# A change to a kernel

A Trainium2 kernel in Tile for eight cores. Each change is traced through the code before it is run; then its result is given, and at the end why.

## The inputs

From the reference program:

~~~python
D_MODEL = 1024
BATCH = 1
SEQ = 1024
DEPTH = 2
A_HEADS = 8
A_HEAD_DIM = 64
A_WIDTH = A_HEADS * A_HEAD_DIM
IDX_HEADS = 8
IDX_DIM = 64
TOPK_MAX = 256
Q_BLOCK = 128
REL_BUCKETS = 32
REL_MAX_DIST = 128
B_HEADS = 4
B_KEY_DIM = 64
B_VAL_DIM = 128
B_KEY_WIDTH = B_HEADS * B_KEY_DIM
B_VAL_WIDTH = B_HEADS * B_VAL_DIM
GATE_RANK = 16
GATE_NORMALIZER = 16.0
GLA_CHUNK = 64
LRU_WIDTH = D_MODEL
LRU_BLOCKS = 4
LRU_BLOCK_DIM = LRU_WIDTH // LRU_BLOCKS
CONV_WIDTH = 4
LRU_C = 8.0
EPS = 1e-6
N_EVEN = (DEPTH + 1) // 2
N_ODD = DEPTH // 2
EVEN_SPLIT_SIZES = (
    A_WIDTH, A_WIDTH, A_WIDTH, A_WIDTH,
    IDX_HEADS * IDX_DIM, IDX_DIM, IDX_HEADS,
    B_KEY_WIDTH, B_KEY_WIDTH, B_VAL_WIDTH,
    B_VAL_WIDTH, GATE_RANK,
)
EVEN_IN = sum(EVEN_SPLIT_SIZES)
MIX_WIDTH_EVEN = A_WIDTH + B_VAL_WIDTH
kernel_name = "hybrid_dsa_gla_rglru_sandwich"
_drawn_inputs = setup_float32
def setup_float32(seed: int = 0) -> dict:
    key = jax.random.key(0)
    ks = jax.random.split(key, 20)
    f32 = jnp.float32
    def nrm(k, shape, scale):
        return jax.random.normal(k, shape, f32) * scale
    u = jax.random.uniform(ks[16], (N_ODD, LRU_WIDTH), f32, 0.9, 0.999)
    a0 = u ** (1.0 / LRU_C)
    return {
        'x': nrm(ks[0], (BATCH, SEQ, D_MODEL), 1.0),
        'rel_bias': nrm(ks[1], (REL_BUCKETS, A_HEADS), 0.2),
        'pre_norm': 1.0 + nrm(ks[2], (DEPTH, D_MODEL), 0.05),
        'post_norm': 1.0 + nrm(ks[3], (DEPTH, D_MODEL), 0.05),
        'even_w_in': nrm(ks[4], (N_EVEN, D_MODEL, EVEN_IN), D_MODEL ** -0.5),
        'even_gate_w2': nrm(ks[5], (N_EVEN, GATE_RANK, B_KEY_WIDTH), GATE_RANK ** -0.5),
        'even_gate_b2': nrm(ks[6], (N_EVEN, B_KEY_WIDTH), 0.1),
        'even_w_out': nrm(ks[7], (N_EVEN, MIX_WIDTH_EVEN, D_MODEL), MIX_WIDTH_EVEN ** -0.5),
        'odd_w_in': nrm(ks[8], (N_ODD, D_MODEL, 2 * LRU_WIDTH), D_MODEL ** -0.5),
        'odd_conv_w': nrm(ks[9], (N_ODD, CONV_WIDTH, LRU_WIDTH), CONV_WIDTH ** -0.5),
        'odd_conv_b': nrm(ks[10], (N_ODD, LRU_WIDTH), 0.02),
        'odd_w_a': nrm(ks[11], (N_ODD, LRU_BLOCKS, LRU_BLOCK_DIM, LRU_BLOCK_DIM), LRU_BLOCK_DIM ** -0.5),
        'odd_b_a': nrm(ks[12], (N_ODD, LRU_WIDTH), 0.02),
        'odd_w_x': nrm(ks[13], (N_ODD, LRU_BLOCKS, LRU_BLOCK_DIM, LRU_BLOCK_DIM), LRU_BLOCK_DIM ** -0.5),
        'odd_b_x': nrm(ks[14], (N_ODD, LRU_WIDTH), 0.02),
        'odd_lambda': jnp.log(a0) - jnp.log1p(-a0),
        'odd_w_out': nrm(ks[15], (N_ODD, LRU_WIDTH, D_MODEL), LRU_WIDTH ** -0.5),
    }
def setup_float32(seed=0):
    import zlib
    import numpy as np
    out = dict(_drawn_inputs(seed))
    spreads = {}
    factors = {'rel_bias': 3.087, 'odd_b_a': 22.387, 'odd_b_x': 8.0}
    for name, (base, spread) in spreads.items():
        noise = np.random.default_rng([zlib.crc32(name.encode()), seed]).standard_normal(out[name].shape)
        drawn = base * np.exp(spread * noise) if base else spread * noise
        out[name] = __import__('jax').numpy.asarray(drawn.astype(out[name].dtype))
    for name, factor in factors.items():
        out[name] = (out[name] * factor).astype(out[name].dtype)
    return out
def setup_inputs():
    return {k: jnp.asarray(v).astype(jnp.bfloat16) for k, v in setup_float32(0).items()}
~~~

## The kernel

This version passes the check below. Parts that the changes do not touch are left out, as marked.

~~~python
import contextlib
import math
import numpy as np
import ml_dtypes
import concourse.bass as bass
from concourse import mybir
dt = mybir.dt
A = mybir.AluOpType
F = mybir.ActivationFunctionType
X = mybir.AxisListType.X
BF, FP = dt.bfloat16, dt.float32
GROUPS = [list(range(8))]
NEG = -1.0e30
TOPK = 256.0
N_BISECT = 11
BIGNEG = -1.0e25
def input_shard_spec():
    return {"x": (None, ("core_a", "core_b", "hbm"), None)}
def _bucket(n):
    n = np.maximum(n, 0)
    nf = np.maximum(n, 1).astype(np.float32)
    large = 16 + (np.log(nf / np.float32(16)) / np.float32(math.log(8.0)) * np.float32(16)).astype(np.int32)
    return np.where(n < 16, n, np.minimum(large, 31))
def _consts():
    bf = ml_dtypes.bfloat16
    p = np.arange(128)
    j = np.arange(2048)
    cmask = np.where(j[None, :] - 1024 <= p[:, None], 0.0, BIGNEG).astype(bf)
    ident = np.eye(128, dtype=np.float32).astype(bf)
    jj = np.arange(384)
    d = jj - 127
# ... lines 32 to 37 left out
    pm = (np.arange(8)[None, :] < np.arange(8)[:, None]).astype(np.float32)
    return cmask, ident, oneh.astype(bf), pm
def kernel(tc, ins, outs):
    nc = tc.nc
# ... lines 42 to 49 left out
    pid_dve = nc.vector.partition_id()
    x_d = ins["x"]
    w_in = ins["even_w_in"]
    ET = mybir.EngineType
    es = contextlib.ExitStack()
    with es:
        P = es.enter_context(tc.sbuf_pool(name="main", bufs=1))
        W2 = es.enter_context(tc.sbuf_pool(name="work", bufs=2))
        PS = es.enter_context(tc.psum_pool(name="ps", bufs=1))
        DR = es.enter_context(tc.tile_pool(name="dr", bufs=1, space=bass.MemoryType.DRAM))
        es.enter_context(tc.manual_schedule(engines={ET.SP, ET.PE, ET.Activation, ET.DVE}))
        stage = [None]
        def T(shape, dtype, name, **k):
            return P.tile(shape, dtype, name=name, **k)
        def L(shape, dtype, name, **k):
            return stage[0].tile(shape, dtype, name=name, **k)
        es0 = contextlib.ExitStack()
        stage[0] = es0.enter_context(tc.sbuf_pool(name="layer0", bufs=1))
        def big(name):
            return PS.tile([128, 1024], FP, name=name, tag="big", bufs=2)
        def sm(name, shape=(128, 512), dtype=FP):
            return PS.tile(list(shape), dtype, name=name, tag="sm", bufs=4)
        def after(load, inst):
            tc.add_manual_dep(load.ins, inst.ins.name,
                              mybir.DependencyInfo(mybir.DependencyClass.Sync, mybir.DependencyReason.DATA), reason="load order")
        def behind(inst, first):
            tc.add_manual_dep(inst.ins, first.ins.name,
                              mybir.DependencyInfo(mybir.DependencyClass.NoSync, mybir.DependencyReason.DATA), reason="issue order")
        def load(dst, src):
            return nc.sync.dma_start(out=dst, in_=src)
        def load2(dst, src):
            return nc.scalar.dma_start(out=dst, in_=src)
        def wsl(lo, hi):
            return w_in[0, :, lo:hi].rearrange("(k p) f -> p k f", p=128)
        x = T([128, 1024], BF, "x")
        load(x[:], x_d[0, :, :])
        ident = T([128, 128], BF, "ident")
        load(ident[:], ident_d[:, :])
        prm = T([56, 128], BF, "prm")
        load2(prm[0:16, :], ins["pre_norm"][:, :].rearrange("l (k p) -> (l k) p", p=128))
        w_ik = L([128, 8, 72], BF, "w_ik")
        load(w_ik[:], wsl(2560, 2632))
        w_lr = L([128, 8, 16], BF, "w_lr")
        load(w_lr[:], wsl(4168, 4184))
        w2 = L([17, 256], BF, "w2")
        load2(w2[0:16, :], ins["even_gate_w2"][0, :, :])
        load2(w2[16:17, :], ins["even_gate_b2"][0:1, :])
        relb = L([32, 8], BF, "relb")
        load2(relb[:], ins["rel_bias"][:, :])
        oneh = L([32, 384], BF, "oneh")
        load2(oneh[:], oneh_d[:, :])
        load2(prm[16:24, :], ins["odd_lambda"][0, :].rearrange("(k p) -> k p", p=128))
        load2(prm[24:56, :], ins["odd_conv_w"][0].rearrange("j (k p) -> (j k) p", p=128))
        WQ = T([128, 8, 1024], BF, "WQ", tag="WQ")
        load(WQ[:, :, 512:1024], wsl(2048, 2560))
        pm = T([128, 8], FP, "pm")
        load(pm[:], pm_d[bass.ds(pid_sp, 1), :].partition_broadcast(128))
        cmask = L([128, 1024], BF, "cmask", tag="cm")
# ... lines 108 to 122 left out
        nc.vector.memset(wt[:], 0.0)
        def warm(n, size=128, when=None):
            pw = sm("pw")
            for i in range(n):
                mm = nc.tensor.matmul(pw[:, 0:size], lhsT=wt[:, 0:128], rhs=wt[:, 0:size], start=True, stop=True)
                if i == 0 and when is not None:
                    after(mm, when)
        ident32 = T([128, 128], FP, "ident32")
        nc.gpsimd.tensor_copy(ident32[:], ident[:])
        ones32 = T([128, 128], FP, "ones32")
        nc.gpsimd.memset(ones32[:], 1.0)
# ... lines 134 to 140 left out
        def rstd_of(ss, n, name):
            v = T([128, ss.shape[1]], FP, name + "v")
            r = T([128, ss.shape[1]], FP, name + "r")
            nc.gpsimd.tensor_scalar(out=v[:], in0=ss[:], scalar1=1.0 / n, scalar2=1e-6, op0=A.mult, op1=A.add)
            last_pow[0] = nc.gpsimd.tensor_tensor(out=r[:], in0=v[:], in1=mhalf[:].to_broadcast(list(ss.shape)), op=A.pow)
            return r
        def rstd2(src, name, scale=1.0):
            sa = T([128, 2], FP, name + "s")
            nc.scalar.activation(junk[:, 0:512], src[:, 0:512], F.Square, scale=scale / 32.0, accum_out=sa[:, 0:1])
            nc.vector.tensor_tensor_reduce(out=junk[:, 512:1024], in0=src[:, 512:1024], in1=src[:, 512:1024], scale=scale * scale / 1024.0, scalar=0.0,
                                           op0=A.mult, op1=A.add, accum_out=sa[:, 1:2])
            v = T([128, 1], FP, name + "v")
            rr = T([128, 1], FP, name + "r")
            nc.gpsimd.tensor_scalar(out=v[:], in0=sa[:, 0:1], scalar1=sa[:, 1:2], scalar2=1e-6, op0=A.add, op1=A.add)
            last_pow[0] = nc.gpsimd.tensor_tensor(out=rr[:], in0=v[:], in1=mhalf[:], op=A.pow)
            return rr
        def transposed(src, wcol, name, act=True):
            dst = T([128, 8, 128], BF, name, tag=name)
            for hf in range(2):
                pt = sm("pt" + name, (128, 4, 128), BF)
                for q in range(4):
                    k = hf * 4 + q
                    nc.tensor.transpose(pt[:, q, :], src[:, k * 128:(k + 1) * 128], ident[:])
                if hf == 0 or not act:
                    sl = slice(hf * 4, hf * 4 + 4)
                    nc.vector.tensor_tensor(out=dst[:, sl, :], in0=pt[:], in1=wcol[:, sl].unsqueeze(2).to_broadcast([128, 4, 128]), op=A.mult)
                else:
                    for q in range(4):
                        nc.scalar.activation(dst[:, 4 + q, :], pt[:, q, :], F.Copy, scale=wcol[:, 4 + q:5 + q])
            return dst
        streams = iter(range(100))
        def allgather(dst, src):
            with tc.high_priority(), tc.collective(replica_groups=GROUPS, shared_outs=[dst], sems=1, stream=next(streams)) as cc:
                (r,) = cc.sems
                inc = cc.remote_dma_broadcast_einops(dst, src, remote_sem=r, repeat="R p f -> S p R f")
                cc.wait_inc(r, inc, acquire=[dst])
        r0 = rstd2(x, "r0")
        pow0 = last_pow[0]
# ... lines 179 to 263 left out
        WK = T([128, 8, 1024], BF, "WK", tag="WK")
        ld_k = load(WK[:, :, 0:512], wsl(512, 1024))
        after(ld_k, ev_graw)
        Ge = DR.tile([8, 384], BF, name="Ge")
        load(Ge[:], Gexp[:])
        Gd = DR.tile([8, 384], BF, name="Gd")
# ... lines 270 to 279 left out
        def acc(h, hf):
            nc.tensor.matmul(psc[hf][:, 0:512], lhsT=dg[:, h, :], rhs=rls[hf, h][:], start=(h == 0), stop=(h == 7))
        def mask(hf):
            nc.tensor.matmul(psc[hf][:, 0:512], lhsT=ident[:], rhs=cmask[:, hf * 512:(hf + 1) * 512], start=False, stop=True, skip_group_check=True)
        amax2 = T([128, 2], FP, "amax2")
        def accs(u):
            hf, h2 = u
            acc(2 * h2, hf)
            acc(2 * h2 + 1, hf)
            if h2 == 3:
                nc.vector.tensor_reduce(out=amax2[:, hf:hf + 1], in_=psc[hf][:, 0:512], axis=X, op=A.max, apply_absolute_value=True)
            if h2 == 3 and hf == 0:
                nc.vector.tensor_scalar(out=amax2[:, 0:1], in0=amax2[:, 0:1], scalar1=1e-12, scalar2=None, op0=A.max)
        units = [(hf, h2) for hf in range(2) for h2 in range(4)]
        for n, (hf, h2) in enumerate(units):
            for par in range(2):
# ... lines 296 to 298 left out
                rl = W2.tile([128, 512], BF, name="rl", tag="rl", bufs=4)
# ... lines 300 to 316 left out
        def k_chunk(c):
            for k in range(8):
                nc.tensor.matmul(pk[:, c, :], lhsT=WK[:, k, c * 128:(c + 1) * 128], rhs=xnT[:, k, :], start=(k == 0), stop=(k == 7))
# ... lines 320 to 326 left out
        for hf in range(2):
            nc.scalar.activation(s32[:, hf * 512:(hf + 1) * 512], psc[hf][:, 0:512], F.Copy, scale=rn[:], bias=0.5)
        KG = L([128, 8, 512], BF, "KG")
# ... lines 330 to 388 left out
        nc.tensor.matmul(pGc[:, 0, :], lhsT=usb[:, 0:128], rhs=sp[:], start=True, stop=True)
        nc.tensor.matmul(pGc[:, 1, :], lhsT=usb[:, 128:256], rhs=sp[:], start=True, stop=True)
        eq = L([128, 256], FP, "eq")
        ek = L([128, 256], FP, "ek")
        et = L([128, 256], FP, "et")
        nc.scalar.activation(et[:], pGc[:, 1, :], F.Exp)
        nc.scalar.activation(eq[:], pGc[:, 0, :], F.Exp)
        ev_ek = nc.scalar.activation(ek[:], pGc[:, 0, :], F.Exp, scale=-1.0)
        pgt = sm("pgt", (128, 2, 2))
        for p2 in range(2):
            nc.tensor.matmul(pgt[:, p2, :], lhsT=sp[:, p2 * 128:(p2 + 1) * 128], rhs=usb[:, 256:258], start=True, stop=True)
        U_own = L([128, 130], FP, "U_own")
        nc.scalar.copy(U_own[:, 128:130], pgt[:, :, 0])
# ... lines 402 to 404 left out
        def q_chunk(c):
            for k in range(8):
                nc.tensor.matmul(pq[:, c, :], lhsT=WQ[:, k, c * 128:(c + 1) * 128], rhs=xnT[:, k, :], start=(k == 0), stop=(k == 7))
# ... lines 408 to 410 left out
        q_chunk(3)
        qT = L([128, 4, 128], BF, "qT")
        ev_qT = nc.scalar.copy(qT[:], pq[:])
        pv = sm("pv", (128, 8, 64))
        for k in range(8):
            nc.tensor.matmul(pv[:], lhsT=xnT[:, k, :], rhs=WK[:, k, 512:1024], start=(k == 0), stop=(k == 7))
        nc.scalar.copy(v1v[:, :, 0:64], pv[:])
        VG = L([128, 8, 520], BF, "VG")
# ... lines 419 to 425 left out
        E = [L([128, 9, 4, 128], BF, "Ea"), L([128, 9, 4, 128], BF, "Eb")]
        for one in E:
            behind(nc.gpsimd.memset(one[:, 0], 0.0), pow0)
        def e_block(j):
            pl = big("pl")
            for par in range(2):
                for h2 in range(4):
                    b0 = par * 64
                    nc.tensor.matmul(pl[:, par * 512 + h2 * 128:par * 512 + (h2 + 1) * 128], lhsT=KG[b0:b0 + 64, j, h2 * 128:(h2 + 1) * 128],
                                     rhs=qT[b0:b0 + 64, h2, :], start=True, stop=True)
            for par in range(2):
                ev = nc.scalar.activation(E[par][:, 1 + j].rearrange("p a b -> p (a b)"), pl[:, par * 512:(par + 1) * 512], F.Exp, scale=0.125)
            return ev
        ev_e0 = e_block(0)
        w_ag = L([128, 8, 512], BF, "w_ag")
# ... lines 441 to 449 left out
        kt_ = nc.gpsimd.tensor_tensor(out=kt[:], in0=qk[:, 256:512], in1=et[:], op=A.mult)
        qd = L([128, 256], BF, "qd")
        kd = L([128, 256], BF, "kd")
        bis9 = bisect(1, kt_)
        qd_ = nc.gpsimd.tensor_tensor(out=qd[:], in0=qk[:, 0:256], in1=eq[:], op=A.mult)
        behind(qd_, bis9)
        bis10 = bisect(1, qd_)
        behind(nc.gpsimd.tensor_tensor(out=kd[:], in0=qk[:, 256:512], in1=ek[:], op=A.mult), bis10)
        sel = select()
        e_block(2)
        e_block(3)
        pbv = sm("pbv")
        for k in range(8):
            nc.tensor.matmul(pbv[:], lhsT=xnT[:, k, :], rhs=w_b[:, k, 512:1024], start=(k == 0), stop=(k == 7))
        bv = L([128, 512], BF, "bv")
        nc.scalar.copy(bv[:], pbv[:])
        e_block(4)
        e_block(5)
        pqd = sm("pqd", (128, 4, 128), BF)
        for c in range(2):
            nc.tensor.transpose(pqd[:, c, :], qd[:, c * 128:(c + 1) * 128], ident[:])
            nc.tensor.transpose(pqd[:, 2 + c, :], kd[:, c * 128:(c + 1) * 128], ident[:])
        pU = sm("pU", (128, 2, 128))
        for h in range(4):
            r0_ = (h % 2) * 64
            nc.tensor.matmul(pU[r0_:r0_ + 64, h // 2, :], lhsT=kt[:, h * 64:(h + 1) * 64], rhs=bv[:, h * 128:(h + 1) * 128],
                             start=True, stop=True)
        nc.scalar.copy(U_own[:, 0:128].bitcast(BF), pU[:].rearrange("p a b -> p (a b)"))
        UG = L([128, 8, 130], FP, "UG")
        allgather(UG[:], U_own[:])
        ev_e6 = e_block(6)
        e_block(7)
        band = E[1][:, bass.ds(pid_pool, 2)]
        nc.gpsimd.tensor_tensor(out=band, in0=band, in1=Tb[:, :, 1::2, ::-1], op=A.mult)
        band = E[0][:, bass.ds(pid_dve, 2)]
        nc.vector.tensor_tensor(out=band, in0=band, in1=Tb[:, :, 0::2, ::-1], op=A.mult)
        w_bg = L([128, 8, 512], BF, "w_bg")
        ld_bg = load(w_bg[:], wsl(3656, 4168))
        after(ld_bg, ev_e6)
        w_o = L([128, 8, 1024], BF, "w_o", tag="WB")
        wo_src = ins["even_w_out"][0].rearrange("(k p) f -> p k f", p=128)
        load(w_o[:, 0:4], wo_src[:, 0:4])
        load(w_o[:, 4:8], wo_src[:, 4:8])
        np0 = T([128, 1024], BF, "npost0")
        load(np0[:], ins["post_norm"][0:1, :].partition_broadcast(128))
        w_xr = T([128, 8, 1024], BF, "w_xr", tag="WQ")
        def odd_half(dst, hf, lo_):
            load(dst[:, :, hf * 512:(hf + 1) * 512], ins["odd_w_in"][0, :, lo_ + hf * 512:lo_ + (hf + 1) * 512].rearrange("(k p) f -> p k f", p=128))
        for hf in range(2):
            odd_half(w_xr, hf, 0)
        w_g = T([128, 8, 1024], BF, "w_g", tag="WK")
        for hf in range(2):
            odd_half(w_g, hf, 1024)
        def gate_mm(wt, name):
            pg = sm("pg" + name)
            for k in range(8):
                nc.tensor.matmul(pg[:], lhsT=xnT[:, k, :], rhs=wt[:, k, :], start=(k == 0), stop=(k == 7))
            return pg
        def gate_act(pg, name):
            th = L([128, 512], BF, "th" + name)
            nc.scalar.activation(th[:], pg[:], F.Tanh, scale=0.5)
            return th
        def gate_mul(pg, th, name):
            s = L([128, 512], FP, "sg" + name)
            nc.vector.scalar_tensor_tensor(out=s[:], in0=th[:], scalar=1.0, in1=pg[:], op0=A.add, op1=A.mult)
            return s
        warm(16)
        selT = L([128, 8, 128], BF, "selT", tag="dg")
        for hf in range(2):
            pselT = sm("pselT", (128, 4, 128), BF)
            for c in range(4):
                nc.tensor.transpose(pselT[:, c, :], sel[:, (hf * 4 + c) * 128:(hf * 4 + c + 1) * 128], ident[:])
            if hf == 0:
                nc.scalar.copy(selT[:, 0:4], pselT[:])
            else:
                nc.vector.tensor_copy(selT[:, 4:8], pselT[:])
        warm(3)
        pga = gate_mm(w_ag, "a")
        mixin = L([128, 1024], BF, "mixin")
        pavs = [sm("pav0", (128, 4, 65)), sm("pav1", (128, 4, 65))]
        rsum = T([128, 8], FP, "rsum")
        def gated(h):
            nc.vector.scalar_tensor_tensor(out=mixin[:, h * 64:(h + 1) * 64], in0=pavs[h % 2][:, h // 2, 0:64], scalar=rsum[:, h:h + 1],
                                           in1=sag[:, h * 64:(h + 1) * 64], op0=A.mult, op1=A.mult)
        def attend(h):
            par, h2 = h % 2, h // 2
            Pt = W2.tile([128, 8, 128], BF, name="Pt", tag="Pt", bufs=3)
            nc.vector.tensor_tensor(out=Pt[:], in0=E[par][:, 1:9, h2, :], in1=selT[:], op=A.mult)
            for c in range(8):
                nc.tensor.matmul(pavs[par][:, h2, :], lhsT=Pt[:, c, :], rhs=VG[:, c, h * 65:(h + 1) * 65],
                                 start=(c == 0), stop=(c == 7))
        okc = T([128, 2], FP, "okc")
        def in_range(par):
            o1 = T([128, 4], FP, f"o1{par}")
            o2 = T([128, 4], FP, f"o2{par}")
            nc.vector.tensor_scalar(out=o1[:], in0=pavs[par][:, :, 64], scalar1=1e-15, scalar2=None, op0=A.is_ge)
            nc.vector.tensor_scalar(out=o2[:], in0=pavs[par][:, :, 64], scalar1=1e30, scalar2=None, op0=A.is_le)
            nc.vector.tensor_tensor_reduce(out=o2[:], in0=o1[:], in1=o2[:], scale=1.0, scalar=0.0, op0=A.mult, op1=A.add, accum_out=okc[:, par:par + 1])
        attend(0)
        gm = T([128, 2, 8], FP, "gm")
# ... lines 550 to 556 left out
        for p2 in range(2):
            nc.scalar.activation(wE[:, p2, :], cum[:, p2, :], F.Exp, scale=-1.0, bias=tot[:, p2:p2 + 1])
        qkT = L([128, 4, 128], BF, "qkT")
        nc.scalar.copy(qkT[:], pqd[:])
        AT0 = L([128, 4, 128], BF, "AT0")
        for par in range(2):
            pA = sm("pA", (128, 2, 128))
            b0 = par * 64
            for g in range(2):
                nc.tensor.matmul(pA[:, g, :], lhsT=qkT[b0:b0 + 64, 2 + g, :], rhs=qkT[b0:b0 + 64, g, :], start=True, stop=True)
            nc.scalar.copy(AT0[:, par::2, :], pA[:])
        AT = L([128, 4, 128], BF, "AT")
# ... lines 569 to 573 left out
        US = L([128, 7, 2, 128], BF, "US")
        nc.gpsimd.tensor_tensor(out=US[:, 0:4], in0=UG[:, 0:4, 0:128].bitcast(BF).rearrange("p j (a v) -> p j a v", a=2),
                                in1=wS[:, 0:4].unsqueeze(3).to_broadcast([128, 4, 2, 128]), op=A.mult)
        for j in range(4, 7):
            for p2 in range(2):
                nc.scalar.activation(US[:, j, p2, :], UG[:, j, p2 * 64:(p2 + 1) * 64].bitcast(BF), F.Copy, scale=wS[:, j, p2:p2 + 1])
        for h in (4, 6):
            attend(h)
# ... lines 582 to 587 left out
        for j in range(7):
            nc.tensor.matmul(pS[:], lhsT=ident[:], rhs=US[:, j], start=(j == 0), stop=(j == 6))
        Sb = L([128, 4, 128], BF, "Sb")
        behind(nc.gpsimd.memset(Sb[:], 0.0), pow0)
# ... lines 592 to 594 left out
        attend(7)
        po = [sm("po0", (128, 2, 128)), sm("po1", (128, 2, 128))]
        for h in range(4):
            nc.tensor.matmul(po[h // 2][:, h % 2, :], lhsT=AT[:, h, :], rhs=bv[:, h * 128:(h + 1) * 128], start=True, stop=False)
            nc.tensor.matmul(po[h // 2][:, h % 2, :], lhsT=qkT[:, h // 2, :], rhs=Sb[:, h, :], start=False, stop=True)
        nc.vector.reciprocal(rsum[:, 0::2], pavs[0][:, :, 64])
        sbg = gate_mul(pgb, thb, "b")
        for h in (0, 2, 4, 6):
            gated(h)
# ... lines 604 to 609 left out
        for h in range(4):
            nc.scalar.activation(junk[:, 0:128], po[h // 2][:, h % 2, :], F.Square, scale=2.0 / 128.0 ** 0.5, accum_out=ssh[:, h:h + 1])
        nc.vector.tensor_scalar(out=ssh[:], in0=ssh[:], scalar1=256e-6, scalar2=None, op0=A.add)
        rh = T([128, 4], FP, "rh")
        nc.gpsimd.tensor_tensor(out=rh[:], in0=ssh[:], in1=mhalf[:].to_broadcast([128, 4]), op=A.pow)
        mT = T([128, 8, 128], BF, "mT", tag="xT")
        def mixin_T(half):
            pta = sm("pta", (128, 4, 128), BF)
            for q in range(4):
                k = half * 4 + q
                nc.tensor.transpose(pta[:, q, :], mixin[:, k * 128:(k + 1) * 128], ident[:])
            nc.scalar.copy(mT[:, half * 4:half * 4 + 4, :], pta[:])
        mixin_T(0)
        pok = sm("pok", (1, 1))
        nc.tensor.matmul(pok[:], lhsT=okc[:, 0:1], rhs=onec[:], start=True, stop=False)
        nc.tensor.matmul(pok[:], lhsT=okc[:, 1:2], rhs=onec[:], start=False, stop=False)
        nc.tensor.matmul(pok[:], lhsT=rbok[:], rhs=onec[0:32, :], start=False, stop=True)
        flag = T([1, 1], dt.int32, "flag")
        nc.vector.tensor_scalar(out=flag[:], in0=pok[:], scalar1=1279.5, scalar2=None, op0=A.is_lt)
        unsafe = nc.values_load(flag[0:1, 0:1], engines=[ET.PE, ET.DVE, ET.Activation, ET.SP], min_val=0, max_val=1)
        ea = E[0][:].rearrange("p a b c -> p (a b c)")
        eb = E[1][:].rearrange("p a b c -> p (a b c)")
        lg = ea[:, 0:2304].bitcast(FP)
        trf = ea[:, 2304:4352].rearrange("p (h t) -> p h t", h=8)
        Pf = eb[:, 0:1024]
        PfT = eb[:, 1024:2048].rearrange("p (c q) -> p c q", c=8)
        msk = eb[:, 2304:4352].bitcast(FP)
        mx = T([128, 1], FP, "mx")
        rs = T([128, 1], FP, "rs")
        for grp in range(2):
            with tc.If(unsafe > 0):
                if grp == 0:
                    load(trf, raw_band)
                    nc.vector.memset(lg[:, 0:128], 0.0)
                    nc.vector.tensor_scalar(out=msk, in0=sel[:], scalar1=-1.0, scalar2=-NEG, op0=A.add, op1=A.mult)
                fb = sm("fb")
                ptf = fb[:].bitcast(BF).rearrange("p (c q) -> p c q", c=8)
                for h in range(grp * 4, grp * 4 + 4):
                    b0, h2 = (h % 2) * 64, h // 2
                    plf = big("plf")
                    for hf in range(2):
                        nc.tensor.matmul(plf[:, hf * 512:(hf + 1) * 512], lhsT=qT[b0:b0 + 64, h2, :],
                                         rhs=KG[b0:b0 + 64, hf * 4:hf * 4 + 4, h2 * 128:(h2 + 1) * 128], start=True, stop=True)
                    nc.scalar.activation(lg[:, 128:1152], plf[:], F.Copy, scale=0.125)
                    win = lg[:, bass.ds(pid_dve * 128, 256)]
                    nc.vector.tensor_tensor(out=win, in0=win, in1=trf[:, h, ::-1], op=A.add)
                    nc.vector.tensor_tensor(out=lg[:, 128:1152], in0=lg[:, 128:1152], in1=msk, op=A.add)
                    nc.vector.tensor_reduce(out=mx[:], in_=lg[:, 128:1152], axis=X, op=A.max)
                    nc.vector.tensor_scalar(out=mx[:], in0=mx[:], scalar1=-1.0, scalar2=None, op0=A.mult)
                    nc.scalar.activation(Pf, lg[:, 128:1152], F.Exp, bias=mx[:])
                    for c in range(8):
                        nc.tensor.transpose(ptf[:, c, :], Pf[:, c * 128:(c + 1) * 128], ident[:])
                    nc.scalar.copy(PfT, ptf)
                    pvf = fb[:, 0:65]
                    for c in range(8):
                        nc.tensor.matmul(pvf, lhsT=PfT[:, c, :], rhs=VG[:, c, h * 65:(h + 1) * 65], start=(c == 0), stop=(c == 7))
                    nc.vector.reciprocal(rs[:], pvf[:, 64:65])
                    nc.vector.scalar_tensor_tensor(out=mixin[:, h * 64:(h + 1) * 64], in0=pvf[:, 0:64], scalar=rs[:],
                                                   in1=sag[:, h * 64:(h + 1) * 64], op0=A.mult, op1=A.mult)
                if grp == 1:
                    mixin_T(0)
        for h in range(4):
            hs = slice(512 + h * 128, 512 + (h + 1) * 128)
            nc.vector.scalar_tensor_tensor(out=mixin[:, hs], in0=po[h // 2][:, h % 2, :], scalar=rh[:, h:h + 1], in1=sbg[:, h * 128:(h + 1) * 128], op0=A.mult, op1=A.mult)
        pm01 = [big("pmix0"), big("pmix1")]
        warm(4)
        for order in ((0, 1, 2, 3), (4, 5, 6, 7)):
            if order[0]:
                mixin_T(1)
            for hf in range(2):
                for k in order:
                    nc.tensor.matmul(pm01[hf][:, 0:512], lhsT=mT[:, k, :], rhs=w_o[:, k, hf * 512:(hf + 1) * 512],
                                     start=(k == 0), stop=(k == 7))
        es0.close()
        stage[0] = es.enter_context(tc.sbuf_pool(name="layer1", bufs=1, reuse_waits="tile"))
        b8 = L([8, 3, 128], BF, "b8")
        for i, n in enumerate(["odd_conv_b", "odd_b_a", "odd_b_x"]):
            load(b8[:, i, :], ins[n][0, :].rearrange("(k p) -> k p", p=128))
        def bias(dst, i, hf):
            nc.tensor.matmul(dst[:], lhsT=b8[:, i, :], rhs=ident[0:8, hf * 4:hf * 4 + 4].unsqueeze(2).to_broadcast([8, 4, 128]), start=True, stop=False,
                             skip_group_check=True)
        w_ax = L([128, 2, 8, 256], BF, "w_ax")
        load(w_ax[:, 0], ins["odd_w_a"][0].rearrange("n (k p) e -> p (n k) e", p=128))
        load(w_ax[:, 1], ins["odd_w_x"][0].rearrange("n (k p) e -> p (n k) e", p=128))
        w_oo = L([128, 8, 1024], BF, "w_oo")
        load(w_oo[:], ins["odd_w_out"][0].rearrange("(k p) f -> p k f", p=128))
        np1 = L([128, 1024], BF, "npost1")
        load(np1[:], ins["post_norm"][1:2, :].partition_broadcast(128))
        H2 = [slice(0, 512), slice(512, 1024)]
        def sumsq2(srcs, name, scale=1.0):
            sa = T([128, 2], FP, name + "s")
            for i, one in enumerate(srcs):
                nc.scalar.activation(junk[:, H2[i]], one, F.Square, scale=scale / 32.0, accum_out=sa[:, i:i + 1])
            v = T([128, 1], FP, name + "v")
            rr = T([128, 1], FP, name + "r")
            nc.gpsimd.tensor_scalar(out=v[:], in0=sa[:, 0:1], scalar1=sa[:, 1:2], scalar2=1e-6, op0=A.add, op1=A.add)
            nc.gpsimd.tensor_tensor(out=rr[:], in0=v[:], in1=mhalf[:], op=A.pow)
            return rr
        rp0 = sumsq2([pm01[0][:, 0:512], pm01[1][:, 0:512]], "rp0")
        pn = L([128, 1024], FP, "pn", tag="pn")
        x1b = T([128, 1024], BF, "x1b", tag="xn")
        for hf in range(2):
            nc.vector.tensor_tensor(out=pn[:, H2[hf]], in0=pm01[hf][:, 0:512], in1=np0[:, H2[hf]], op=A.mult)
        for hf in range(2):
            nc.vector.scalar_tensor_tensor(out=x1b[:, H2[hf]], in0=pn[:, H2[hf]], scalar=rp0[:], in1=x[:, H2[hf]], op0=A.mult, op1=A.add)
        r1 = sumsq2([x1b[:, H2[0]], x1b[:, H2[1]]], "r1")
        hT = T([128, 8, 128], BF, "hT1", tag="hT1")
        for hf in range(2):
            pt = sm("pthT1", (128, 4, 128), BF)
            for q in range(4):
                k = hf * 4 + q
                nc.tensor.transpose(pt[:, q, :], x1b[:, k * 128:(k + 1) * 128], ident[:])
            nc.vector.tensor_tensor(out=hT[:, hf * 4:hf * 4 + 4, :], in0=pt[:],
                                    in1=npre[:, 1, hf * 4:hf * 4 + 4].unsqueeze(2).to_broadcast([128, 4, 128]), op=A.mult)
        R1 = T([128, 128], FP, "R1")
        dr1 = T([128, 128], FP, "dr1")
        XR = L([128, 8, 131], BF, "XR")
        pxs = []
        def px_half(hf):
            px = sm("px", (128, 4, 128))
            pxs.append(px)
            for q in range(4):
                i = hf * 4 + q
                for k in range(8):
                    nc.tensor.matmul(px[:, q, :], lhsT=w_xr[:, k, i * 128:(i + 1) * 128], rhs=hT[:, k, :], start=(k == 0), stop=(k == 7))
        px_half(0)
        nc.vector.tensor_scalar(out=dr1[:], in0=ident32[:], scalar1=r1[:], scalar2=None, op0=A.mult)
        pR = sm("pR", (128, 128))
        nc.tensor.matmul(pR[:], lhsT=ones32[:], rhs=dr1[:], start=True, stop=True)
        nc.scalar.copy(R1[:], pR[:])
        px_half(1)
        R4 = R1[:].unsqueeze(1).to_broadcast([128, 4, 128])
        for hf in range(2):
            nc.vector.tensor_tensor(out=XR[:, hf * 4:hf * 4 + 4, 3:131], in0=pxs[hf][:], in1=R4, op=A.mult)
        tails = T([128, 8, 3], BF, "tails")
        nc.vector.tensor_copy(tails[:], XR[:, :, 128:131])
        HB = T([128, 9, 24], BF, "HB")
        nc.gpsimd.memset(HB[:, 0, :], 0.0)
        allgather(HB[:, 1:9, :], tails[:].rearrange("p a b -> p (a b)"))
        hn = T([128, 8, 128], BF, "hn", tag="xT")
        for hf in range(2):
            nc.vector.tensor_tensor(out=hn[:, hf * 4:hf * 4 + 4], in0=hT[:, hf * 4:hf * 4 + 4], in1=R4, op=A.mult)
        sgT = L([128, 8, 128], FP, "sgT")
        def g_half(hf):
            pgx = sm("pgx", (128, 4, 128))
            for q in range(4):
                i = hf * 4 + q
                for k in range(8):
                    nc.tensor.matmul(pgx[:, q, :], lhsT=w_g[:, k, i * 128:(i + 1) * 128], rhs=hn[:, k, :], start=(k == 0), stop=(k == 7))
            return pgx
        def g_act(hf, pgx):
            thg = L([128, 4, 128], FP, "thg", tag="thg", bufs=2)
            nc.scalar.activation(thg[:], pgx[:], F.Tanh, scale=0.5)
            return thg
        def g_mul(hf, pgx, thg):
            nc.vector.scalar_tensor_tensor(out=sgT[:, hf * 4:hf * 4 + 4, :], in0=thg[:], scalar=1.0, in1=pgx[:], op0=A.add, op1=A.mult)
# ... lines 766 to 768 left out
        pgx0 = g_half(0)
        thg0 = g_act(0, pgx0)
        XC = L([128, 8, 128], BF, "XC")
        warm(6)
        pcs = []
        for hf in range(2):
# ... lines 775 to 777 left out
        for hf in range(2):
            pc = pcs[hf]
            for q in range(4):
                i = hf * 4 + q
                for j in range(4):
                    nc.tensor.matmul(pc[:, q, :], lhsT=cd[:, j * 8 + i, :], rhs=XR[:, i, j:j + 128], start=False, stop=(j == 3), skip_group_check=True)
            nc.scalar.copy(XC[:, hf * 4:hf * 4 + 4, :], pc[:])
        g_mul(0, pgx0, thg0)
        AA = L([128, 8, 128], FP, "AA")
        UU = L([128, 8, 128], FP, "UU")
        LS = T([128, 8], FP, "LS")
        CS = T([128, 2, 8], FP, "CS")
        hraw = L([128, 8, 128], FP, "hraw", tag="hr")
        gates = []
        for hf in range(2):
            pr = sm("pr", (128, 4, 128))
            pi = sm("pi", (128, 4, 128))
            for wi, pp in ((0, pr), (1, pi)):
                bias(pp, 1 + wi, hf)
                for q in range(4):
                    i = hf * 4 + q
                    n, eh = i // 2, i % 2
                    for kk_ in range(2):
                        nc.tensor.matmul(pp[:, q, :], lhsT=w_ax[:, wi, 2 * n + kk_, eh * 128:(eh + 1) * 128], rhs=XC[:, 2 * n + kk_, :],
                                         start=False, stop=(kk_ == 1), skip_group_check=True)
            gates.append((pr, pi))
        ws, tls = [], []
        for hf in range(2):
            sl = slice(hf * 4, hf * 4 + 4)
            pr, pi = gates[hf]
            tr = L([128, 4, 128], FP, "tr", tag="tr", bufs=2)
            ti = L([128, 4, 128], FP, "ti", tag="ti", bufs=2)
            nc.scalar.activation(tr[:], pr[:], F.Tanh, scale=0.5)
            la = L([128, 4, 128], FP, "la", tag="la", bufs=2)
            for q in range(4):
                i = hf * 4 + q
                nc.vector.scalar_tensor_tensor(out=la[:, q, :], in0=tr[:, q, :], scalar=1.0, in1=lam4[:, i:i + 1].to_broadcast([128, 128]),
                                               op0=A.add, op1=A.mult, accum_out=LS[:, i:i + 1])
            nc.scalar.activation(ti[:], pi[:], F.Tanh, scale=0.5)
            nc.scalar.activation(AA[:, sl, :], la[:], F.Exp)
            tl = L([128, 4, 128], FP, "tl", tag="tl", bufs=2)
            nc.scalar.activation(tl[:], la[:], F.Tanh, scale=-0.5)
            nc.vector.scalar_tensor_tensor(out=ti[:], in0=ti[:], scalar=1.0, in1=XC[:, sl, :], op0=A.add, op1=A.mult)
            nc.vector.scalar_tensor_tensor(out=ti[:], in0=AA[:, sl, :], scalar=1.0, in1=ti[:], op0=A.add, op1=A.mult)
            ws.append(ti)
            tls.append(tl)
        nc.scalar.activation(CS[:, 0, :], LS[:], F.Exp)
        pgx1 = g_half(1)
        thg1 = g_act(1, pgx1)
        for hf in range(2):
            sl = slice(hf * 4, hf * 4 + 4)
            mu = L([128, 4, 128], FP, "mu", tag="mu", bufs=2)
            nc.scalar.activation(mu[:], tls[hf][:], F.Sqrt, scale=0.25)
            if hf == 0:
                nc.vector.tensor_tensor(out=UU[:, sl, :], in0=ws[hf][:], in1=mu[:], op=A.mult)
            else:
                nc.gpsimd.tensor_tensor(out=UU[:, sl, :], in0=ws[hf][:], in1=mu[:], op=A.mult)
            for i in range(hf * 4, hf * 4 + 4):
                nc.vector.tensor_tensor_scan(out=hraw[:, i, :], data0=AA[:, i, :], data1=UU[:, i, :], initial=0.0, op0=A.mult, op1=A.add)
        cs_ = nc.vector.tensor_copy(CS[:, 1, :], hraw[:, :, 127])
        CG = T([128, 8, 16], FP, "CG")
        allgather(CG[:], CS[:].rearrange("p a b -> p (a b)"))
        g_mul(1, pgx1, thg1)
        cgv = CG[:].rearrange("p j (b i) -> p b i j", b=2)
        ca = T([128, 8, 8], FP, "ca")
        ch = T([128, 8, 8], FP, "ch")
        nc.vector.tensor_tensor(out=ca[:], in0=cgv[:, 0], in1=pmA[:].unsqueeze(1).to_broadcast([128, 8, 8]), op=A.mult)
        nc.vector.tensor_tensor(out=ch[:], in0=cgv[:, 1], in1=pm[:].unsqueeze(1).to_broadcast([128, 8, 8]), op=A.mult)
        nc.vector.tensor_tensor(out=ca[:], in0=ca[:], in1=pmC[:].unsqueeze(1).to_broadcast([128, 8, 8]), op=A.add)
        hc = T([128, 8, 8], FP, "hc")
        nc.vector.tensor_tensor_scan(out=hc[:].rearrange("p a b -> p (a b)"), data0=ca[:].rearrange("p a b -> p (a b)"),
                                     data1=ch[:].rearrange("p a b -> p (a b)"), initial=0.0, op0=A.mult, op1=A.add)
        hh = L([128, 8, 128], FP, "hh", tag="hr")
        yT = L([128, 8, 128], BF, "yT")
        warm(11, 512, cs_)
        pf = [sm("pf0"), sm("pf1")]
        for i in range(8):
            nc.vector.tensor_tensor_scan(out=hh[:, i, :], data0=AA[:, i, :], data1=UU[:, i, :], initial=hc[:, i, 7:8], op0=A.mult, op1=A.add)
            eng = nc.vector if i in (3, 7) else nc.gpsimd
            eng.tensor_tensor(out=yT[:, i, :], in0=hh[:, i, :], in1=sgT[:, i, :], op=A.mult)
            for hf in range(2):
                nc.tensor.matmul(pf[hf][:], lhsT=yT[:, i, :], rhs=w_oo[:, i, hf * 512:(hf + 1) * 512], start=(i == 0), stop=(i == 7))
        rf = sumsq2([pf[0][:], pf[1][:]], "rpf", 0.5)
        pn1 = L([128, 1024], FP, "pn1", tag="pn")
        for hf in range(2):
            nc.vector.scalar_tensor_tensor(out=pn1[:, H2[hf]], in0=pf[hf][:], scalar=0.5, in1=np1[:, H2[hf]], op0=A.mult, op1=A.mult)
        fin = L([128, 1024], BF, "fin")
        nc.vector.scalar_tensor_tensor(out=fin[:], in0=pn1[:], scalar=rf[:], in1=x1[:], op0=A.mult, op1=A.add)
        FA = L([128, 8, 1024], BF, "FA")
# ... lines 867 to 870 left out
~~~

## The check

Each version is built for the chip and then run in the instruction-level simulator with its race detector on. The run must end, and the outputs must be finite and agree with the reference within bounds. A version can fail by a data race, a semaphore race, a deadlock, NaN or inf, wrong values, a read of memory that it has not written, or a refusal by the build. The simulator fills memory that was never written with NaN and refuses most reads of bytes that still belong to an earlier tile. Tile gives a tile its slot at its first write; tiles of one tag take their slots in the order in which the code first writes them, while other ready work may be reordered; a deadlock over slots is found when the kernel is built. The race detector takes semaphore waits and drains, with what follows from them, as order. Queue order serves between TensorE's matmuls and transposes, except in the row-tile case below; on another engine it does not order a compute instruction's write after an earlier compute instruction's read, whatever the distance. It also counts as data races, when nothing orders them, two engines on one PSUM bank and 32-partition quadrant, reads included; two matmuls from different row tiles of one tiling mode into one bank and quadrant; and two Pool instructions in which different Q7 cores both read or both write the same 16 partitions, the cores being counted from each operand's start partition. A wait on an engine's compute instruction covers its earlier compute instructions. Most reads of SBUF or PSUM bytes last written under another tensor's name are refused, padding included.

## Change 1, to the kernel above

~~~diff
--- before.py
+++ after.py
@@ -77,8 +77,8 @@
                               mybir.DependencyInfo(mybir.DependencyClass.NoSync, mybir.DependencyReason.DATA), reason="issue order")
         def load(dst, src):
             return nc.sync.dma_start(out=dst, in_=src)
-        def load2(dst, src):
-            return nc.scalar.dma_start(out=dst, in_=src)
+        def load2(dst, src, eng=nc.gpsimd):
+            return eng.dma_start(out=dst, in_=src)
         def wsl(lo, hi):
             return w_in[0, :, lo:hi].rearrange("(k p) f -> p k f", p=128)
         x = T([128, 1024], BF, "x")
@@ -86,13 +86,13 @@
         ident = T([128, 128], BF, "ident")
         load(ident[:], ident_d[:, :])
         prm = T([56, 128], BF, "prm")
-        load2(prm[0:16, :], ins["pre_norm"][:, :].rearrange("l (k p) -> (l k) p", p=128))
+        load2(prm[0:16, :], ins["pre_norm"][:, :].rearrange("l (k p) -> (l k) p", p=128), nc.scalar)
         w_ik = L([128, 8, 72], BF, "w_ik")
         load(w_ik[:], wsl(2560, 2632))
         w_lr = L([128, 8, 16], BF, "w_lr")
         load(w_lr[:], wsl(4168, 4184))
         w2 = L([17, 256], BF, "w2")
-        load2(w2[0:16, :], ins["even_gate_w2"][0, :, :])
+        load2(w2[0:16, :], ins["even_gate_w2"][0, :, :], nc.scalar)
         load2(w2[16:17, :], ins["even_gate_b2"][0:1, :])
         relb = L([32, 8], BF, "relb")
         load2(relb[:], ins["rel_bias"][:, :])
@@ -465,10 +465,6 @@
         nc.scalar.copy(bv[:], pbv[:])
         e_block(4)
         e_block(5)
-        pqd = sm("pqd", (128, 4, 128), BF)
-        for c in range(2):
-            nc.tensor.transpose(pqd[:, c, :], qd[:, c * 128:(c + 1) * 128], ident[:])
-            nc.tensor.transpose(pqd[:, 2 + c, :], kd[:, c * 128:(c + 1) * 128], ident[:])
         pU = sm("pU", (128, 2, 128))
         for h in range(4):
             r0_ = (h % 2) * 64
@@ -477,6 +473,10 @@
         nc.scalar.copy(U_own[:, 0:128].bitcast(BF), pU[:].rearrange("p a b -> p (a b)"))
         UG = L([128, 8, 130], FP, "UG")
         allgather(UG[:], U_own[:])
+        pqd = sm("pqd", (128, 4, 128), BF)
+        for c in range(2):
+            nc.tensor.transpose(pqd[:, c, :], qd[:, c * 128:(c + 1) * 128], ident[:])
+            nc.tensor.transpose(pqd[:, 2 + c, :], kd[:, c * 128:(c + 1) * 128], ident[:])
         ev_e6 = e_block(6)
         e_block(7)
         band = E[1][:, bass.ds(pid_pool, 2)]
@@ -619,14 +619,28 @@
                 k = half * 4 + q
                 nc.tensor.transpose(pta[:, q, :], mixin[:, k * 128:(k + 1) * 128], ident[:])
             nc.scalar.copy(mT[:, half * 4:half * 4 + 4, :], pta[:])
+        pm01 = [big("pmix0"), big("pmix1")]
+        def mix(half):
+            for hf in range(2):
+                for k in range(half * 4, half * 4 + 4):
+                    nc.tensor.matmul(pm01[hf][:, 0:512], lhsT=mT[:, k, :], rhs=w_o[:, k, hf * 512:(hf + 1) * 512], start=(k == 0), stop=(k == 7),
+                                     skip_group_check=True)
+        warm(4, 512)
         mixin_T(0)
+        warm(2, 512)
         pok = sm("pok", (1, 1))
         nc.tensor.matmul(pok[:], lhsT=okc[:, 0:1], rhs=onec[:], start=True, stop=False)
         nc.tensor.matmul(pok[:], lhsT=okc[:, 1:2], rhs=onec[:], start=False, stop=False)
         nc.tensor.matmul(pok[:], lhsT=rbok[:], rhs=onec[0:32, :], start=False, stop=True)
         flag = T([1, 1], dt.int32, "flag")
         nc.vector.tensor_scalar(out=flag[:], in0=pok[:], scalar1=1279.5, scalar2=None, op0=A.is_lt)
-        unsafe = nc.values_load(flag[0:1, 0:1], engines=[ET.PE, ET.DVE, ET.Activation, ET.SP], min_val=0, max_val=1)
+        for h in range(4):
+            hs = slice(512 + h * 128, 512 + (h + 1) * 128)
+            nc.vector.scalar_tensor_tensor(out=mixin[:, hs], in0=po[h // 2][:, h % 2, :], scalar=rh[:, h:h + 1], in1=sbg[:, h * 128:(h + 1) * 128],
+                                           op0=A.mult, op1=A.mult)
+        mix(0)
+        unsafe = nc.values_load(flag[0:1, 0:1], engines=[ET.PE, ET.DVE, ET.Activation, ET.SP], min_val=0, max_val=1,
+                                skip_runtime_bounds_check_because="a comparison wrote it: 0 or 1")
         ea = E[0][:].rearrange("p a b c -> p (a b c)")
         eb = E[1][:].rearrange("p a b c -> p (a b c)")
         lg = ea[:, 0:2304].bitcast(FP)
@@ -668,18 +682,10 @@
                                                    in1=sag[:, h * 64:(h + 1) * 64], op0=A.mult, op1=A.mult)
                 if grp == 1:
                     mixin_T(0)
-        for h in range(4):
-            hs = slice(512 + h * 128, 512 + (h + 1) * 128)
-            nc.vector.scalar_tensor_tensor(out=mixin[:, hs], in0=po[h // 2][:, h % 2, :], scalar=rh[:, h:h + 1], in1=sbg[:, h * 128:(h + 1) * 128], op0=A.mult, op1=A.mult)
-        pm01 = [big("pmix0"), big("pmix1")]
-        warm(4)
-        for order in ((0, 1, 2, 3), (4, 5, 6, 7)):
-            if order[0]:
-                mixin_T(1)
-            for hf in range(2):
-                for k in order:
-                    nc.tensor.matmul(pm01[hf][:, 0:512], lhsT=mT[:, k, :], rhs=w_o[:, k, hf * 512:(hf + 1) * 512],
-                                     start=(k == 0), stop=(k == 7))
+                    mix(0)
+        mixin_T(1)
+        mix(1)
+        warm(11, 512)
         es0.close()
         stage[0] = es.enter_context(tc.sbuf_pool(name="layer1", bufs=1, reuse_waits="tile"))
         b8 = L([8, 3, 128], BF, "b8")
@@ -748,7 +754,7 @@
         allgather(HB[:, 1:9, :], tails[:].rearrange("p a b -> p (a b)"))
         hn = T([128, 8, 128], BF, "hn", tag="xT")
         for hf in range(2):
-            nc.vector.tensor_tensor(out=hn[:, hf * 4:hf * 4 + 4], in0=hT[:, hf * 4:hf * 4 + 4], in1=R4, op=A.mult)
+            nc.gpsimd.tensor_tensor(out=hn[:, hf * 4:hf * 4 + 4], in0=hT[:, hf * 4:hf * 4 + 4], in1=R4, op=A.mult)
         sgT = L([128, 8, 128], FP, "sgT")
         def g_half(hf):
             pgx = sm("pgx", (128, 4, 128))
@@ -823,13 +829,12 @@
             tls.append(tl)
         nc.scalar.activation(CS[:, 0, :], LS[:], F.Exp)
         pgx1 = g_half(1)
-        thg1 = g_act(1, pgx1)
         for hf in range(2):
             sl = slice(hf * 4, hf * 4 + 4)
             mu = L([128, 4, 128], FP, "mu", tag="mu", bufs=2)
             nc.scalar.activation(mu[:], tls[hf][:], F.Sqrt, scale=0.25)
             if hf == 0:
-                nc.vector.tensor_tensor(out=UU[:, sl, :], in0=ws[hf][:], in1=mu[:], op=A.mult)
+                uu_ = nc.vector.tensor_tensor(out=UU[:, sl, :], in0=ws[hf][:], in1=mu[:], op=A.mult)
             else:
                 nc.gpsimd.tensor_tensor(out=UU[:, sl, :], in0=ws[hf][:], in1=mu[:], op=A.mult)
             for i in range(hf * 4, hf * 4 + 4):
@@ -837,6 +842,7 @@
         cs_ = nc.vector.tensor_copy(CS[:, 1, :], hraw[:, :, 127])
         CG = T([128, 8, 16], FP, "CG")
         allgather(CG[:], CS[:].rearrange("p a b -> p (a b)"))
+        thg1 = g_act(1, pgx1)
         g_mul(1, pgx1, thg1)
         cgv = CG[:].rearrange("p j (b i) -> p b i j", b=2)
         ca = T([128, 8, 8], FP, "ca")
@@ -849,7 +855,7 @@
                                      data1=ch[:].rearrange("p a b -> p (a b)"), initial=0.0, op0=A.mult, op1=A.add)
         hh = L([128, 8, 128], FP, "hh", tag="hr")
         yT = L([128, 8, 128], BF, "yT")
-        warm(11, 512, cs_)
+        warm(19, 512, uu_)
         pf = [sm("pf0"), sm("pf1")]
         for i in range(8):
             nc.vector.tensor_tensor_scan(out=hh[:, i, :], data0=AA[:, i, :], data1=UU[:, i, :], initial=hc[:, i, 7:8], op0=A.mult, op1=A.add)
~~~

### Trace

1. The hunks, in order.
 - `load2` gains `eng=nc.gpsimd`. `prm[0:16]` and `w2[0:16]` pass `nc.scalar`. `w2[16:17]`, `relb`, `oneh`, `prm[16:24]` and `prm[24:56]` now go through the Pool queue.
 - `pqd` (tag `sm`) and its four transposes move after `pU` and the `UG` allgather.
 - `pm01` (tag `big`) and a new `mix(half)` are placed before `mixin_T(0)`, with `warm(4, 512)` and `warm(2, 512)` around it. The GLA writes to `mixin[:, 512:1024]` and `mix(0)` now precede `values_load`, which skips its bounds check.
 - After `mixin_T(0)` in the `If` for `grp == 1`, `mix(0)` is repeated. After the `If` come `mixin_T(1)`, `mix(1)`, `warm(11, 512)`. The old block is removed.
 - `hn` moves to Pool.
 - `thg1` moves after the `CG` allgather. `uu_` is named, and `warm(19, 512, uu_)` replaces `warm(11, 512, cs_)`.

2. Loads on the Pool queue. Is each transfer legal there? All sources are bf16 inputs or constants made as bf16 (`oneh.astype(bf)`), and the destinations are `BF`, so there is no cast and no transpose. The Trainium skill's DMA page lets GpSimd issue plain copies. `w2[0:16]` and `w2[16:17]` are disjoint partitions, as are the three parts of `prm`, so two queues never meet on the same bytes. Readers get Tile's semaphore from each DMA. Closed.

3. `pqd` after `pU`. Tag `sm` has 4 slots, and first writes now go `pbv`, `pU`, `pqd`. `pU` is freed by the `U_own` copy, and `pbv` by the `bv` copy. `pqd` stays until `nc.scalar.copy(qkT[:], pqd[:])`, as before, so it holds one slot through `pselT`, `pga` and the first write of `pav0` in both versions. `qd` and `kd` are written by Pool much earlier. The move shortens the life of `pqd` and adds no reader. Nothing fails here.

4. The GLA writes moved up. `po`, `rh` and `sbg` are all written before this point: `rh` by `pow`, `sbg` by `gate_mul`. Columns 512 to 1023 of `mixin` are untouched in the `If`, where `h*64` runs from 0 to 448, so the `If` writes columns 0 to 511 only. No value changes.

5. Does repeating `mix(0)` spoil the sums? First pass: hf 0, k = 0 has `start=True`, k = 1..3 add. In the `If`, k = 0 starts again, which clears the bits over the bank and overwrites columns 0 to 511; k = 1..3 add on the new `mT`. `mix(1)` then adds k = 4..7, stop at 7. `pm01[0]` and `pm01[1]` use columns 0 to 511 of separate two-bank tiles, so neither group's `start` touches the other's bank. Numerically right with the `If` taken or not.

6. The `big` slots. `big` is `PS.tile([128, 1024], FP, name=name, tag="big", bufs=2)`: 4 KiB per partition, 2 banks; two slots make 4 banks. `sm` has 4 slots of one bank. 4 + 4 = 8 banks, all of PSUM, so no third `big` slot exists.

7. Who holds `big` before the `If`? The last earlier printed users are `e_block(6)` and `e_block(7)`, whose `pl` tiles are released by their `Exp` activations. Then `mix(0)` makes the first write of `pmix0` (hf 0, k 0) and of `pmix1` (hf 1, k 0). Both slots are taken, by tiles first written before the `If`.

8. When are they released? A tile's release depends on all its accessors. `pmix0` and `pmix1` are accessed by `mix(0)` in the `If`, by `mix(1)` after it, by `rp0 = sumsq2([pm01[0][:, 0:512], pm01[1][:, 0:512]], ...)` and by the `pn` multiplies from `pm01[hf]`. All of the later ones stand after both `If` blocks.

9. Is a `big` slot asked for in between? Yes: in the `If`, `for h in range(grp * 4, grp * 4 + 4)` runs `plf = big("plf")`, whose matmuls write it. First trip, grp 0, h = 0: the first write of `plf` needs a slot, so it must wait for `pmix0`'s release. That release needs the `sumsq2` activation and `pn` multiply, which need `mix(1)`. `mix(1)` is on PE, and the manual schedule covers `ET.PE`, so it follows the `plf` matmul in program order. The `If` is also scheduled as one unit, so nothing after it can be pulled inside. Middle trip h = 2 and last trip h = 7 ask likewise.

10. Could the branch never running at run time save it? `tc.If(unsafe > 0)` is a runtime condition; its body is traced and given slots at the build whatever `flag` will hold. Could `plf` precede `pmix0` in the tag's order? Tiles of a tag are first written in code order, and `mix(0)` stands in the code before the `If`. Before the change, `pm01` was made and written after the `If`, where the last `plf` tiles were already released by their `lg` copies. The cycle is `plf` write, release of `pmix0`, read of `pmix0`, `mix(1)`, `plf` write.

11. Remaining places. `hn` on Pool: `hT`, `R1` and `hn` are all SBUF, so there is no PSUM operand. Tile adds the waits for `g_half`. Moving `thg1` leaves `pgx1` (tag `sm`) held until `g_mul`, as before, and `pw`, `pf0` and `pf1` find the slots of `pr` and `pi`, read by the `tr` and `ti` activations. The `mu` square roots no longer precede an interposed Tanh, and data are unaffected. `uu_` is the DVE multiply of hf 0, which does not depend on the warm matmuls, so `after` adds no cycle. In `sm`, before the `If`, `pta`, `pok` and the two `pw` tiles have their readers or last writers ahead of the `If`, so `fb` gets a slot. `flag` is 0 or 1 from `is_lt`, so skipping the bounds check is harmless.

12. Weighing. Data order, legality and values close in the other hunks. The one fault is the `big` tag: two slots both held across an `If` that asks for the same tag. It does not depend on timing or on the data, and it is met at the build's slot allocation, before any run. The forecast is a deadlock over PSUM slots, found when the kernel is built.

Verdict before the run: it deadlocks (chance of passing: 4 in 100).

### Result

The version deadlocked.

~~~text
concourse.bass_interp.DeadlockException: Deadlock detected!
Tile plf_1126 (needed by I-1121, BassTileConditionalBlock from kernel.py::654) is waiting for a slot of tag 'big' of pool 'ps' (bufs=2); all of that tag's slots are held by pmix0_1079, pmix1_1080.
If the tiles on a line above must be live at the same time, raise bufs= for their tag or give some of them another tag.
Core 0, ins I-1238, BassTileConditionalBlock from kernel.py::654 deadlocked waiting for instruction I-1174, InstMatmult from kernel.py::679 to complete in instruction I-1238
Core 0, ins I-1238, BassTileConditionalBlock from kernel.py::654 deadlocked waiting for instruction I-1237, InstTensorScalarPtr from kernel.py::681 to complete in instruction I-1238
Core 0, ins I-1238, BassTileConditionalBlock from kernel.py::654 deadlocked waiting for instruction I-1149, InstMatmult from kernel.py::679 to complete in instruction I-1238
Core 0, ins I-1238, BassTileConditionalBlock from kernel.py::654 deadlocked waiting for instruction I-1124, InstTensorScalarPtr from kernel.py::658 to complete in instruction I-1238
Core 0, ins I-1238, BassTileConditionalBlock from kernel.py::654 deadlocked waiting for instruction I-1225, InstMatmult from kernel.py::675 to complete in instruction I-1238
Core 0, ins I-1238, BassTileConditionalBlock from kernel.py::654 deadlocked waiting for instruction I-1137, InstMatmult from kernel.py::675 to complete in instruction I-1238
Core 0, ins I-1238
~~~

## Trying a fix

Steps 9 and 10 found it: `plf_1126` is the first `plf` in the `If`, and `pmix0_1079` and `pmix1_1080` hold both `big` slots. Each uses one bank of two, so one tile can carry both halves, leaving `plf` a slot and the early `mix(0)` in place.

~~~diff
--- before.py
+++ after.py
@@ -620,5 +620,6 @@
                 nc.tensor.transpose(pta[:, q, :], mixin[:, k * 128:(k + 1) * 128], ident[:])
             nc.scalar.copy(mT[:, half * 4:half * 4 + 4, :], pta[:])
-        pm01 = [big("pmix0"), big("pmix1")]
+        pmix = big("pmix")
+        pm01 = [pmix[:, 0:512], pmix[:, 512:1024]]
         def mix(half):
             for hf in range(2):
~~~

One `big` slot now stays free across both `If` blocks, and each `plf` is released by its `lg` copy before the next head writes. The halves sit in separate banks, so neither `start=True` clears the other's bits. PSUM stays at 8 banks. The remaining risk is a second fault behind the build's stop, in the `sm` slots or in left-out lines that call `load2`; the printed lines show none, so a pass is likely. Chance of passing: 83 in 100.

The patched version deadlocked.

~~~text
concourse.bass_interp.DeadlockException: Deadlock detected!
Tile plf_1125 (needed by I-1120, BassTileConditionalBlock from kernel.py::655) is waiting for a slot of tag 'big' of pool 'ps' (bufs=2); only 1 of that tag's slots is held (by pmix_1079), but this control-flow block can't start until as many are free as its body uses.
If the tiles on a line above must be live at the same time, raise bufs= for their tag or give some of them another tag.
Core 0, ins I-1237, BassTileConditionalBlock from kernel.py::655 deadlocked waiting for instruction I-1199, InstMatmult from kernel.py::680 to complete in instruction I-1237
Core 0, ins I-1237, BassTileConditionalBlock from kernel.py::655 deadlocked waiting for instruction I-1174, InstMatmult from kernel.py::680 to complete in instruction I-1237
[cut]
~~~

### A second try, on top of the first

The first cause held, but the patch fell short: `pmix_1079` now holds only 1 of the 2 `big` slots, yet the block `I-1120`, wanting `plf_1125`, starts only when as many slots are free as its body uses. The body makes `plf = big("plf")` inside the loop over `h`: four tiles per block, so it uses both slots. The remaining one is held until the `sumsq2` and `pn` reads, which follow `mix(1)` after both blocks. The change's early `mix(0)` set this off. The rest of the message is cut. The repair can keep the body to one slot beside `pmix`: making `plf` once per block, beside `fb`, does so, since each head's `lg` copy reads it before the next head's matmuls. `fb` already works that way, and its `sm` tag has room after the GLA writes.

~~~diff
--- before.py
+++ after.py
@@ -659,8 +659,8 @@
                     nc.vector.tensor_scalar(out=msk, in0=sel[:], scalar1=-1.0, scalar2=-NEG, op0=A.add, op1=A.mult)
                 fb = sm("fb")
+                plf = big("plf")
                 ptf = fb[:].bitcast(BF).rearrange("p (c q) -> p c q", c=8)
                 for h in range(grp * 4, grp * 4 + 4):
                     b0, h2 = (h % 2) * 64, h // 2
-                    plf = big("plf")
                     for hf in range(2):
                         nc.tensor.matmul(plf[:, hf * 512:(hf + 1) * 512], lhsT=qT[b0:b0 + 64, h2, :],
~~~

Each block now makes one `big` tile, which fits beside `pmix`, and grp 1 makes its own after grp 0's is released. Heads alternate row tiles at `b0` 0 and 64 in the same banks, but the `lg` copy stands between their matmuls and Tile waits on it. In `sm`, `fb` and the `pta` of grp 1 ask for two of 4 slots, and none is held by then. Left-out lines and faults beyond the build remain the risk. Chance of passing: 86 in 100.

The patched version passed the check.

The run confirms that a body which makes `plf` once needs no more than the one `big` slot left free beside `pmix`. This cures the fault, for the check, since the version was not run on a chip. It gives up two `plf` tiles at once: a head's matmuls wait for the previous `lg` copy. Whether the run entered the `If` is not shown. "none is held by then" guesses at left-out lines for the last readers of `pavs[1]`.

## Why change 1 failed

The rule that decides the case comes from Tile and the messages. A tile holds its slot until its last accessor, and an `If` is one unit that gets its slots at the build. A release that depends on instructions which the schedule must keep behind the block, as the manual schedule on PE keeps `mix(1)` here, can therefore never serve the block.

The second message adds a further rule: a block whose body uses none of the tiles that already hold a tag's slots starts only when as many slots of the tag are free as its body uses, whatever tiles inside it would free along the way. One free slot was too few for a body that made a new `plf` per head.

Before the change these lines were safe because `pm01` was first written after both blocks, so both slots were free when each block began.

On a chip. The build stops while the instructions are being ordered, so no program exists and nothing reaches a chip.

The trace in hindsight. The forecast of a deadlock was right. Steps 6 to 10 decided it. Step 9 counts the `plf` requests trip by trip; the second run shows that the block asks for all the slots of its body before it starts.

Step 11 has one false remark: "The `mu` square roots no longer precede an interposed Tanh". Before, `thg1` (Tanh) came ahead of the `mu` loop; now it comes after the square roots and the `CG` allgather. So the square roots do now precede that Tanh. The data are unaffected, as the step says.

The doubts of steps 2, 3 and 11 are settled for the simulator by the patched version, which passed with the same lines. That of step 5 is settled only for the path that run took: nothing printed shows whether it entered the `If`. For the restarted sums the ground is the rule on the Trainium skill's PSUM page, that a matmul which opens a group clears its bank's bits and overwrites. The patch puts the two sums in the two banks of one tile, so that reasoning still holds.

To carry over. When a tile's first write is moved ahead of a control-flow block such as `tc.If` and its last accessor stays behind it, count the slots still free in its tag against all that the block's body uses beside those its own tiles already hold, since the block starts only when that many are free.
